# A change to a kernel

A Trainium2 kernel in raw Bass. Each change is traced through the code before it is run; then its result is given, and at the end why.

## The inputs

From the reference program:

~~~python
D_MODEL = 1024
BATCH = 1
SEQ = 256
DEPTH = 2
CHUNK = 64
EPS = 1e-6
SGU_BLOCK = 128
SGU_GROUPS = 8
SGU_WIDTH = D_MODEL // 2
SGU_GDIM = SGU_WIDTH // SGU_GROUPS
GDN_HEADS = 4
GDN_DK = 128
GDN_DV = 128
GDN_CONV = 4
GDN_QK = GDN_HEADS * GDN_DK
GDN_V = GDN_HEADS * GDN_DV
CONV_CH = 2 * GDN_QK + GDN_V
IN_EVEN = 2 * SGU_WIDTH + CONV_CH + GDN_V + 2 * GDN_HEADS
SPLITS_EVEN = (SGU_WIDTH, 2 * SGU_WIDTH, 2 * SGU_WIDTH + CONV_CH,
               2 * SGU_WIDTH + CONV_CH + GDN_V, 2 * SGU_WIDTH + CONV_CH + GDN_V + GDN_HEADS)
MIX_EVEN = SGU_WIDTH + GDN_V
SB_HEADS = 16
SB_DIM = D_MODEL // SB_HEADS
SB_BLOCK = 128
D_FF = 2816
N_EXPERTS = 8
TOP_K = 2
N_EVEN = (DEPTH + 1) // 2
N_ODD = DEPTH // 2
kernel_name = 'hybrid_sgu_gdn_stickbreak_moe_trunk'
~~~

The reference program's inputs, by name, type and shape:

~~~text
x: float32 [1, 256, 1024]
e_norm1: float32 [1, 1024]
e_w_in: float32 [1, 1024, 3080]
e_sgu_ln_g: float32 [1, 512]
e_sgu_ln_b: float32 [1, 512]
e_sgu_w: float32 [1, 8, 128, 128]
e_sgu_b: float32 [1, 8, 128]
e_conv_w: float32 [1, 4, 1536]
e_a_log: float32 [1, 4]
e_dt_bias: float32 [1, 4]
e_o_norm: float32 [1, 128]
e_w_out: float32 [1, 1024, 1024]
e_norm2: float32 [1, 1024]
e_ffn_w1: float32 [1, 1024, 2816]
e_ffn_w3: float32 [1, 1024, 2816]
e_ffn_w2: float32 [1, 2816, 1024]
o_norm1: float32 [1, 1024]
o_w_qkv: float32 [1, 1024, 3072]
o_w_out: float32 [1, 1024, 1024]
o_norm2: float32 [1, 1024]
o_router: float32 [1, 1024, 8]
o_moe_w1: float32 [1, 8, 1024, 2816]
o_moe_w3: float32 [1, 8, 1024, 2816]
o_moe_w2: float32 [1, 8, 2816, 1024]
final_norm: float32 [1024]
~~~

## The kernel

This version passes the check below. Parts that the changes do not touch are left out, as marked.

~~~python
import math
from contextlib import ExitStack
import concourse.bass as bass
from concourse import mybir
F32 = mybir.dt.float32
F32R = mybir.dt.float32r
I32 = mybir.dt.int32
ALU = mybir.AluOpType
ACT = mybir.ActivationFunctionType
AX = mybir.AxisListType
P = 128
EPS = 1e-6
EXP_LN = "natural_log_exp_and_others"
def trunk(nc, x, e_norm1, e_w_in, e_sgu_ln_g, e_sgu_ln_b, e_sgu_w, e_sgu_b, e_conv_w, e_a_log,
          e_dt_bias, e_o_norm, e_w_out, e_norm2, e_ffn_w1, e_ffn_w3, e_ffn_w2, o_norm1, o_w_qkv,
          o_w_out, o_norm2, o_router, o_moe_w1, o_moe_w3, o_moe_w2, final_norm, out):
    SEQ, D = x.shape[1], x.shape[2]
    TILES, DC = SEQ // P, D // P
# ... lines 19 to 25 left out
    CH = 64
    NCH = SEQ // CH
    U = H * TILES
    SB_H, SB_D = 16, 64
    FF = e_ffn_w1.shape[2]
    FC = FF // P
    NE = o_router.shape[2]
    CW = 256
    SLOTS = P
    NB = SEQ // SLOTS
    NK = NB * NE
    assert TILES == 2 and DC == 8 and DK == P and U == 8 and FC == 22
    LEVELS = 6
    assert 2 ** LEVELS == CH
# ... lines 40 to 45 stand in the diff
    A_QKV = A_FFN + PER
    A_WO = A_QKV + N_QKV
    A_MOE = A_WO + N_OUT
    assert PER % RING == 0 and PER % SPLITS == 0 and FG == 11
    HC = DC // 2
# ... lines 51 to 57 left out
    ALL_PARTS, HEAD, REST = range(PER), range(2), range(2, PER)
    SCAT_BANKS = (6, 7, 2, 6)
    def slot_of(i):
        return i % R_EVEN if i < A_FFN else (i - A_FFN) % RING
# ... lines 62 to 77 left out
    with ExitStack() as ctx:
        def sb(name, shape, dt=F32, stack=ctx):
            return stack.enter_context(nc.sbuf_tensor(name, shape, dt))
        def sem(name):
            return ctx.enter_context(nc.semaphore(name))
# ... lines 83 to 94 left out
        before = sb("before", [P, P])
# ... lines 96 to 99 left out
        stat = sb("stat", [P, 5, 6])
# ... lines 101 to 108 left out
        eps_col, one_col, qscale_col = const[:, 0:1], const[:, 1:2], const[:, 2:3]
# ... lines 110 to 141 left out
        w_router = sb("w_router", [P, DC, NE])
        wr_hi = sb("wr_hi", [P, DC, NE], F32R)
        wr_lo = sb("wr_lo", [P, DC, NE], F32R)
        odd = ExitStack()
        NZ = 384
        qT = sb("qT", [P, DC, SEQ], stack=odd)
        kT = sb("kT", [P, DC, SEQ], stack=odd)
        sp_m = sb("sp_m", [P, 2, NZ], stack=odd)
        att = sb("att", [P, 2, NZ], stack=odd)
        odd.close()
        lg = level[:, :, :].rearrange("p a b -> p (a b)").rearrange("p (a n) -> p a n", a=2)
        w_log = gain[:, 0, 0:2 * NZ].rearrange("p (a n) -> p a n", a=2)
        v_att = xn
# ... lines 155 to 161 left out
        y_exp = sb("y_exp", [SLOTS, D])
# ... lines 163 to 167 left out
        router_end = 3 * TILES * NE * NE
        li = y_exp[0:1, router_end:router_end + 5 * NE].rearrange("p (a b) -> p a b", a=5)
        li3 = y_exp[0:1, router_end + 5 * NE:router_end + 13 * NE].rearrange("p (a b) -> p a b", a=8)
        item_f = y_exp[0:1, router_end + 13 * NE:router_end + 16 * NE].rearrange("p (a b) -> p a b", a=3)
        item_i = sb("item_i", [1, 3, 8], I32)
# ... lines 173 to 180 stand in the diff
        pool_own, act_own, vec_own = sem("pool_own"), sem("act_own"), sem("vec_own")
        consts_ready, pads_ready, ident_ready = sem("consts_ready"), sem("pads_ready"), sem("ident_ready")
        h_ready, rinv_ready, xn_ready, xnT_done = sem("h_ready"), sem("rinv_ready"), sem("xn_ready"), sem("xnT_done")
        xh_ready, xl_ready, yh_ready, yl_ready = sem("xh_ready"), sem("xl_ready"), sem("yh_ready"), sem("yl_ready")
        bah_ready, bal_ready, wrh_ready, wrl_ready = (
            sem(n) for n in ("bah_ready", "bal_ready", "wrh_ready", "wrl_ready"))
        act_evac, oh_hi = sem("act_evac"), sem("oh_hi")
        rows_done, colt_ready, ba_done = sem("rows_done"), sem("colt_ready"), sem("ba_done")
        wsT_done, wsT_ready = sem("wsT_done"), sem("wsT_ready")
        ba_sb, gb_act, gb_vec, g_ready = sem("ba_sb"), sem("gb_act"), sem("gb_vec"), sem("g_ready")
        conv_done, silu_even = sem("conv_done"), sem("silu_even")
        gc_done, gc_sb, row_done, exp_row_ready = sem("gc_done"), sem("gc_sb"), sem("row_done"), sem("exp_row_ready")
        gcols_act, kbe_scale = sem("gcols_act"), sem("kbe_scale")
        sq_ready, l2_done, rn_ready, qk_ready = sem("sq_ready"), sem("l2_done"), sem("rn_ready"), sem("qk_ready")
        kb_ready, gam_arg, gam_exp, kk_done, attn_ready, lt_ready = (
            sem(n) for n in ("kb_ready", "gam_arg", "gam_exp", "kk_done", "attn_ready", "lt_ready"))
        qd_ready, turn_done, vb_ready, kbe_ready, kd_ready = (
            sem(n) for n in ("qd_ready", "turn_done", "vb_ready", "kbe_ready", "kd_ready"))
        t_done, t_ready, x_done, x_ready, xt_done, xt_ready = (
            sem(n) for n in ("t_done", "t_ready", "x_done", "x_ready", "xt_done", "xt_ready"))
        sol_done, sol_u, sol_w = sem("sol_done"), sem("sol_u"), sem("sol_w")
        ws_done, vnew_ready, o_done, o_sb, st_done, st_ready = (
            sem(n) for n in ("ws_done", "vnew_ready", "o_done", "o_sb", "st_done", "st_ready"))
        osq_ready, on_done, on_ready, yb_ready = sem("osq_ready"), sem("on_done"), sem("on_ready"), sem("yb_ready")
        gelu_v, ln_var, ln_rstd, v_ready, mix_done, ya_ready = (
            sem(n) for n in ("gelu_v", "ln_var", "ln_rstd", "v_ready", "mix_done", "ya_ready"))
        silu_done, act_ready, hT_done, hTh_ready, hTl_ready = (
            sem(n) for n in ("silu_done", "act_ready", "hT_done", "hTh_ready", "hTl_ready"))
        z_done, log_ready, sp_ready, w_ready, spm_ready = (
            sem(n) for n in ("z_done", "log_ready", "sp_ready", "w_ready", "spm_ready"))
        after_done, la_ready, att_exp, att_ready, oh_done, oh_ready = (
            sem(n) for n in ("after_done", "la_ready", "att_exp", "att_ready", "oh_done", "oh_ready"))
        lgt_done, r_exp, r_d, sel_ready, pos_done, table_ready, items_ready = (
            sem(n) for n in ("lgt_done", "r_exp", "r_d", "sel_ready", "pos_done", "table_ready", "items_ready"))
        prep_col, prep_done, gather_done, back_done, xgh_ready, xgl_ready, back_ready = (
            sem(n) for n in ("prep_col", "prep_done", "gather_done", "back_done", "xgh_ready", "xgl_ready", "back_ready"))
        y_act, y_vec, scat_done, scat_added = sem("y_act"), sem("y_vec"), sem("scat_done"), sem("scat_added")
        out_ready, out_sem = sem("out_ready"), sem("out_sem")
        block = ctx.enter_context(nc.Block())
        def used(eng, i, n=None):
            eng.wait_ge(piece_used, i + 1 if n is None else n * PER + (i + 1))
        def count(n, per, c):
            return c if n is None else n * per + c
        def product(pe, o, a_hi, a_lo, b_hi, b_lo, first, last):
            pe.matmul(o, a_hi, b_hi, start=first, stop=False)
            pe.matmul(o, a_hi, b_lo, start=False, stop=False)
# ... lines 227 to 233 stand in the diff
                for m in range(2):
                    src = w[m * HC * P:(m + 1) * HC * P, c0:c0 + CW].rearrange("(c p) n -> p c n", p=P)
                    sp.dma_start(dst[:, m * HC:(m + 1) * HC, :], src).then_inc(ring_in[slots[i]], 16)
            def item_sources(p, w1, w3, w2):
                kind, g, half = ITEM[p]
                if kind == "up":
                    rows, cs = slice(half * HC * P, (half + 1) * HC * P), slice(g * CW, (g + 1) * CW)
                    return [(m, w, rows, cs) for m, w in enumerate((w1, w3))]
                return [(m, w2, slice((2 * g + m) * P, (2 * g + m + 1) * P), slice(0, D)) for m in range(2)]
            def destination(i, p, m):
# ... lines 244 to 246 left out
                return t[:, m * D:(m + 1) * D]
            for i in range(A_MOE):
                last = before_it(i)
                if last is not None:
                    sp.wait_ge(lo_done, last + 1)
                elif i >= A_FFN:
                    used(sp, A_FFN - 1)
                if A_FFN <= i < A_QKV:
                    for m, w, rows, cs in item_sources(i - A_FFN, e_ffn_w1, e_ffn_w3, e_ffn_w2):
                        src = w[0, rows, cs]
                        if ITEM[i - A_FFN][0] == "up":
                            src = src.rearrange("(c p) n -> p c n", p=P)
                        sp.dma_start(destination(i, i - A_FFN, m), src).then_inc(ring_in[slots[i]], 16)
                else:
                    load_projection(i)
            def load_item(n, e):
                for p in range(PER):
                    i = A_MOE + p
                    need = before_it(i) + 1 if isinstance(n, int) and n == 0 else sp.snap(n * PER + (A_MOE + p - RING + 1))
                    sp.wait_ge(lo_done, need)
                    for m, w, rows, cs in item_sources(p, o_moe_w1, o_moe_w3, o_moe_w2):
                        src = w[0][bass.ds(e, 1), rows, cs]
                        if ITEM[p][0] == "up":
                            src = src.rearrange("e (c p) n -> p (e c) n", p=P)
                        else:
                            src = src.rearrange("e p d -> p (e d)")
                        sp.dma_start(destination(i, p, m), src).then_inc(ring_in[slots[i]], 16)
            with sp.Fori(0, NE) as e:
                load_item(e, e)
            sp.wait_ge(items_ready, 1)
# ... lines 277 to 281 left out
            for t in range(TILES):
                sp.wait_ge(out_ready, t + 1)
                sp.dma_start(out[0, t * P:(t + 1) * P, :], xn[:, t, :]).then_inc(out_sem, 16)
            sp.wait_ge(out_sem, 16 * TILES)
        @block.gpsimd
        def _(pool):
            own = [0]
            def after(ins):
                own[0] += 1
                ins.then_inc(pool_own, 1)
                pool.wait_ge(pool_own, own[0])
# ... lines 293 to 334 left out
            pool.drain().then_inc(consts_ready, 1)
            w = e_sgu_w[0].rearrange("g t s -> t g s")
            pool.dma_start(ws_raw[0:CH, :, 0:CH], w[0:CH, :, 0:CH]).then_inc(ld_ws, 16)
            pool.dma_start(ws_raw[CH:P, :, :], w[CH:P]).then_inc(ld_ws, 16)
            pool.dma_start(ln_g, e_sgu_ln_g[0].partition_broadcast(P)).then_inc(ld_lng, 16)
            pool.dma_start(ln_b, e_sgu_ln_b[0].partition_broadcast(P)).then_inc(ld_lng, 16)
            for m in range(2):
                b = e_sgu_b[0].rearrange("(c m) t -> m c t", m=2)[m].partition_broadcast(CH)
                pool.dma_start(sgu_bias[m * CH:(m + 1) * CH, :, :], b).then_inc(ld_bias, 16)
# ... lines 344 to 347 left out
            pool.dma_start(w_router[:, :, :], o_router[0].rearrange("(c p) e -> p c e", p=P)).then_inc(ld_wr, 16)
# ... lines 349 to 351 left out
            def mask_sp(i):
                pool.wait_ge(sp_ready, i + 1)
                pool.tensor_tensor(diag(sp_m[:, i % 2]), diag(sp_m[:, i % 2]), mask2, ALU.mult).then_inc(spm_ready, 1)
# ... lines 355 to 357 left out
            for i in range(SB_H + 1):
                if i < SB_H:
# ... lines 360 to 362 left out
            pool.wait_ge(att_exp, SB_H)
            gain_load(4, final_norm)
        @block.scalar
        def _(act):
            own = [0]
            def after(ins):
# ... lines 369 to 383 stand in the diff
                        act.activation(x_hi[:, 2 * b:2 * b + 2, :], ps[:, b, :].rearrange("p (c n) -> p c n", c=2),
                                       ACT.Copy).then_inc(xh_ready, 1)
            def split_hi(i, n=None):
                if n is None:
                    act.wait_ge(ring_in[slots[i]], arrivals(i))
                    if i >= SPLITS:
                        used(act, i - SPLITS)
                else:
                    act.wait_ge(ring_in[slots[i]], n * PER_SLOT + arrivals(i))
                    used(act, i - SPLITS, n)
                act.activation(w_hi[i % SPLITS][:, :], ring[slots[i]][:, :], ACT.Copy).then_inc(hi_done, 1)
            act.wait_ge(vec_own, 1)
            act.preload_act_table_set(EXP_LN)
            norm(0)
            act.wait_ge(ld_ba, 16)
            act.activation(ba_hi[:, :, :], w_ba[:, :, :], ACT.Copy).then_inc(bah_ready, 1)
# ... lines 400 to 402 left out
            act.activation(small[:, 1], ba[:, :, 0:H], ACT.Exp, scale=-1.0).then_inc(gb_act, 1)
            act.wait_ge(ld_small, 32)
            act.activation(small[:, 2, 0, :], small[:, 0, 1, :], ACT.Exp).then_inc(gb_act, 1)
            act.wait_ge(gb_vec, 1)
            after(act.activation(small[:, 5], small[:, 4], ACT.Exp, scale=-1.0))
            act.activation(small[:, 6], small[:, 5], ACT.Ln, bias=one_col).then_inc(gb_act, 1)
            act.preload_act_table(ACT.Silu)
            def copy_conv(i):
# ... lines 411 to 413 left out
                act.activation(conv_in[:, 2 * i:2 * i + 2, KCONV - 1:], ps[:, i % 4, :].rearrange("p (c n) -> p c n", c=2),
                               ACT.Copy).then_inc(act_evac, 1)
# ... lines 416 to 424 left out
            for i in (6, 7):
                used(act, i)
                act.activation(yT[:, 4 + 2 * (i - 6):6 + 2 * (i - 6), :], ps[:, i % 4, :].rearrange("p (c n) -> p c n", c=2),
                               ACT.Silu).then_inc(act_evac, 1)
# ... lines 429 to 463 left out
            for u in range(U):
                hd, t = u // TILES, u % TILES
                act.activation(kd[:, u, :], two(0)[:, u * P:(u + 1) * P], ACT.Copy,
                               scale=small[:, 12, t, hd:hd + 1]).then_inc(kd_ready, 1)
            act.wait_ge(kbe_scale, 1)
            for u in range(U):
                hd, t = u // TILES, u % TILES
                act.activation(kbe[:, u, :], two(0)[:, u * P:(u + 1) * P], ACT.Copy,
                               scale=small[:, 13, t, hd:hd + 1]).then_inc(kbe_ready, 1)
            act.wait_ge(sol_done, 1)
            act.activation(w_solT.rearrange("p u n -> p (u n)"), two(4), ACT.Copy).then_inc(sol_w, 1)
            act.wait_ge(ya_ready, 1)
            act.activation(x_hi[:, 0:4, :], yT[:, 0:4, :], ACT.Copy).then_inc(yh_ready, 1)
            for c in range(NCH):
                act.wait_ge(o_done, c + 1)
                act.activation(oT[:, :, c * CH:(c + 1) * CH], ps[:, (7, 3)[c % 2], 0:H * CH].rearrange("p (h n) -> p h n", h=H),
                               ACT.Copy).then_inc(o_sb, 1)
# ... lines 481 to 484 left out
            act.activation(rn[:, H:2 * H, :], rn[:, H:2 * H, :], ACT.Exp, scale=-0.5).then_inc(on_ready, 1)
            act.wait_ge(yb_ready, 1)
            act.activation(x_hi[:, 4:8, :], yT[:, 4:8, :], ACT.Copy).then_inc(yh_ready, 1)
# ... lines 488 to 491 left out
            def ffn(tiles, first, unit0, group0, ahead, n=None, parts=ALL_PARTS, extra={}):
                def silu(g):
                    used(act, first + at_up(g, 1), n)
                    for t in range(tiles):
                        bank = 4 + (tiles * g + t) % (tiles + 1)
                        if tiles * g + t >= 1 or n is not None:
                            act.wait_ge(act_ready, count(n, FG, unit0 + tiles * (g - 1) + t + 1))
                        act.activation(silu_s[:, t, :], ps[:, bank, 0:CW], ACT.Silu).then_inc(silu_done, 1)
                def turned(g):
                    act.wait_ge(hT_done, count(n, FG, group0 + g + 1))
                    if g >= 2:
                        used(act, first + at_down(g - 2), n)
                    act.activation(hT_hi[:, g % 2, :, 0:tiles * P], ps[:, 7 if tiles == 2 else 3, 0:2 * tiles * P].rearrange(
                        "p (j n) -> p j n", j=2), ACT.Copy).then_inc(hTh_ready, 1)
                for p in parts:
                    kind, g, half = ITEM[p]
                    if kind == "up" and half == 1:
                        silu(g)
                    if kind == "up" and half == 0 and g >= 1:
                        turned(g - 1)
                    if p in extra:
                        extra[p]()
                    if p + SPLITS < PER + ahead:
                        split_hi(first + p + SPLITS, n)
# ... lines 516 to 542 stand in the diff
                act.wait_ge(la_ready, i + 1)
# ... lines 544 to 560 stand in the diff
            split_hi(A_MOE + 2)
            act.wait_ge(r_d, 1)
            act.activation(r_small[:, 1], r_small[:, 0], ACT.Exp).then_inc(r_exp, 1)
            act.preload_act_table(ACT.Silu)
            def evac_y(n):
                used(act, A_MOE + PER - 1, n)
                act.activation(y_exp[:, 512:D], ps[0:SLOTS, 1, :], ACT.Copy).then_inc(y_act, 1)
            def evac_xg(k):
                act.wait_ge(gather_done, k + 1)
                for b in range(2):
                    act.activation(x_hi[:, 4 * b:4 * b + 4, 0:SLOTS], ps[:, 6 + b, :].rearrange("p (c n) -> p c n", c=4),
                                   ACT.Copy).then_inc(xgh_ready, 1)
# ... lines 573 to 579 left out
            expert(0, SPLITS, HEAD)
            with act.Fori(0, NE - 1) as n:
                expert(n, SPLITS, REST)
                expert(n + 1, SPLITS, HEAD)
# ... lines 584 to 586 left out
            with act.If(n_more > 0):
                with act.Fori(0, n_more) as it:
                    for p in range(SPLITS):
                        split_hi(A_MOE + p, it + NE)
                    evac_xg(it + NE)
                    expert(it + NE, 0, ALL_PARTS)
            act.preload_act_table_set(EXP_LN)
            norm(4, False)
        @block.tensor
# ... lines 596 to 610 stand in the diff
                pe.wait_ge(lo_done, i + 1)
                return [w[i % SPLITS][:, :].rearrange("p (c n) -> p c n", c=DC) for w in (w_hi, w_lo)]
            def project_T(i, bank):
                hi, lo = piece(i)
                for m in range(2):
                    ms = slice(m * P, (m + 1) * P)
                    for c in range(DC):
                        last = product(pe, ps[:, bank, m * SEQ:(m + 1) * SEQ], hi[:, c, ms], lo[:, c, ms], x_hi[:, c, :],
                                       x_lo[:, c, :], c == 0, c == DC - 1)
                last.then_inc(piece_used, 1)
            def project_N(i, bank):
                hi, lo = piece(i)
                for t in range(TILES):
                    tok = slice(t * P, (t + 1) * P)
                    for c in range(DC):
                        last = product(pe, ps[:, bank, t * CW:(t + 1) * CW], x_hi[:, c, tok], x_lo[:, c, tok], hi[:, c, :],
                                       lo[:, c, :], c == 0, c == DC - 1)
                last.then_inc(piece_used, 1)
# ... lines 629 to 638 left out
            pe.wait_ge(ld_rows, 32)
# ... lines 640 to 643 left out
            pe.wait_ge(ld_ws, 32)
# ... lines 645 to 647 left out
            def decay_rows():
# ... lines 649 to 653 left out
                mm(ps[:, 6, U:2 * U], blk_ones[:, :], g, start=True, stop=True).then_inc(gc_done, 1)
# ... lines 655 to 744 left out
            for c in range(NCH):
                t, p0 = c // 2, (c % 2) * CH
                rows, tok = slice(p0, p0 + CH), slice(c * CH, (c + 1) * CH)
# ... lines 748 to 775 left out
            def ffn(tiles, first, unit0, group0, x, n=None, between=None, parts=ALL_PARTS):
# ... lines 777 to 815 left out
                for p in parts:
# ... lines 817 to 821 left out
                    else:
                        if g == FG - 1:
                            if between is not None:
                                between()
                            turn(g)
                        down(g)
            norm_turn(1)
            x_columns(1)
# ... lines 830 to 849 stand in the diff
                pe.wait_ge(spm_ready, i + 1)
                if i >= 3:
                    pe.wait_ge(la_ready, i - 2)
                o = ps[:, 3 + i % 3]
                mm(o[:, 0:2 * P], neg_after[:, :], sp_m[:, i % 2, 0:2 * P], start=True, stop=True)
                mm(o[:, 2 * P:NZ], neg_after[:, :], sp_m[:, i % 2, 2 * P:NZ], start=True, stop=False)
# ... lines 856 to 861 stand in the diff
                o = ps[(i % 2) * SB_D:(i % 2 + 1) * SB_D, 6 + pr % 2]
                mm(o[:, 0:P], v_att[:, 0, i * SB_D:(i + 1) * SB_D], att[:, i % 2, 0:P], start=True, stop=True)
                mm(o[:, P:2 * P], v_att[:, 0, i * SB_D:(i + 1) * SB_D], att[:, i % 2, 2 * P:NZ], start=True, stop=False)
                mm(o[:, P:2 * P], v_att[:, 1, i * SB_D:(i + 1) * SB_D], att[:, i % 2, P:2 * P], start=False, stop=True)\
# ... lines 866 to 878 stand in the diff
            norm_turn(3)
            x_columns(3)
            pe.wait_ge(wrl_ready, 1)
            narrow(ps[:, 6], wr_hi, wr_lo).then_inc(lgt_done, 1)
            pe.wait_ge(sel_ready, 1)
            o = ps[:, 7]
            mm(o[:, 0:NE], before[:, :], r2[:, 3, 0, :], start=True, stop=True)
            mm(o[:, NE:2 * NE], before[:, :], r2[:, 3, 1, :], start=True, stop=False)
            mm(o[:, NE:2 * NE], ones[:, :], r2[:, 3, 0, :], start=False, stop=True)
            mm(o[:, 2 * NE:3 * NE], ones[:, :], r2[:, 3, 0, :], start=True, stop=False)
            mm(o[:, 2 * NE:3 * NE], ones[:, :], r2[:, 3, 1, :], start=False, stop=True).then_inc(pos_done, 1)
# ... lines 890 to 905 left out
            def scatter(n):
# ... lines 907 to 909 left out
                for m in range(4):
                    t, hf = m // 2, m % 2
# ... lines 912 to 938 left out
        def _(vec):
            own = [0]
            def after(ins):
                own[0] += 1
                ins.then_inc(vec_own, 1)
                vec.wait_ge(vec_own, own[0])
            tt, ts, stt = vec.tensor_tensor, vec.tensor_scalar, vec.scalar_tensor_tensor
# ... lines 946 to 957 stand in the diff
                        cs = slice(2 * b, 2 * b + 2)
                        tt(x_lo[:, cs, :], ps[:, b, :].rearrange("p (c n) -> p c n", c=2), x_hi[:, cs, :].bitcast(F32),
                           ALU.subtract).then_inc(xl_ready, 1)
            def split_lo(i, n=None):
# ... lines 962 to 968 stand in the diff
            for i in range(SPLITS):
                split_lo(i)
            vec.wait_ge(rows_done, 1)
            vec.tensor_copy(colt[:, 0:KCONV * CONV_C + 1], ps[:, 6, 0:KCONV * CONV_C + 1]).then_inc(colt_ready, 1)
# ... lines 973 to 975 left out
            vec.wait_ge(ld_small, 32)
            after(tt(small[:, 14], ba[:, :, H:2 * H], small[:, 0, 0, :].unsqueeze(1).to_broadcast([P, TILES, H]), ALU.add))
            stt(small[:, 4], small[:, 14], -1.0, small[:, 14], ALU.mult, ALU.max).then_inc(gb_vec, 1)
            vec.wait_ge(gb_act, 1)
            after(ts(small[:, 1], small[:, 1], 1.0, None, ALU.add))
            after(vec.reciprocal(small[:, 3], small[:, 1]))
            vec.wait_ge(gb_act, 3)
            after(stt(small[:, 15], small[:, 14], 0.0, small[:, 6], ALU.max, ALU.add))
            stt(small[:, 7], small[:, 15], -1.0, small[:, 2, 0, :].unsqueeze(1).to_broadcast([P, TILES, H]),
# ... lines 985 to 988 left out
            def conv(i):
                vec.wait_ge(act_evac, i + 1)
                for k in range(KCONV):
                    for c in (2 * i, 2 * i + 1):
                        w = colt[:, k * CONV_C + c:k * CONV_C + c + 1]
                        src = conv_in[:, c, k:k + SEQ]
                        if k == 0:
                            ins = ts(qkvT[:, c, :], src, w, None, ALU.mult)
                        else:
                            ins = stt(qkvT[:, c, :], src, w, qkvT[:, c, :], ALU.mult, ALU.add)
# ... lines 999 to 1002 left out
                ins.then_inc(conv_done, 1)
# ... lines 1004 to 1009 left out
            tt(small[:, 11], small[:, 9], small[:, 8], ALU.subtract).then_inc(gc_sb, 1)
# ... lines 1011 to 1015 left out
            for u in range(U):
                hd, t = u // TILES, u % TILES
                ts(gam[:, u, :], two(4)[:, u * P:(u + 1) * P], small[:, 8, t, hd:hd + 1], 0.0,
                   ALU.subtract, ALU.min).then_inc(gam_arg, 1)
# ... lines 1020 to 1067 left out
            for k in range(LEVELS):
                for hf in range(2):
                    us = slice(4 * hf, 4 * hf + 4)
                    vec.wait_ge(t_done, 2 * k + hf + 1)
                    tt(inv_t[:, us, :], ps[:, 4 + hf, :].rearrange("p (u n) -> p u n", u=4), units4(level[:, k, :]),
                       ALU.mult).then_inc(t_ready, 1)
                for hf in range(2):
                    us = slice(4 * hf, 4 * hf + 4)
                    if k < LEVELS - 1:
                        vec.wait_ge(x_done, 2 * k + hf + 1)
                        tt(inv_x[:, us, :], inv_x[:, us, :] if k else units4(ident[:, :]),
                           ps[:, 6 + hf, :].rearrange("p (u n) -> p u n", u=4), ALU.subtract).then_inc(x_ready, 1)
                    vec.wait_ge(xt_done, 2 * k + hf + 1)
                    tt(inv_xt[:, us, :], inv_xt[:, us, :] if k else units4(ident[:, :]),
                       ps[:, 2 + hf, :].rearrange("p (u n) -> p u n", u=4), ALU.subtract).then_inc(xt_ready, 1)
# ... lines 1083 to 1089 left out
            for c in range(NCH):
                t, p0 = c // 2, (c % 2) * CH
                rows = slice(p0, p0 + CH)
# ... lines 1093 to 1096 left out
                else:
                    vec.wait_ge(ws_done, c)
                    tt(vn, u4, ps[rows, 6, :].rearrange("p (h n) -> p h n", h=H), ALU.subtract).then_inc(vnew_ready, 1)
                if c < NCH - 1:
# ... lines 1101 to 1103 left out
                    else:
                        vec.wait_ge(o_done, c + 1)
                        for hd in range(H):
                            ins = stt(state[:, hd, :], state[:, hd, :], exp_row[:, hd, t, p0 + CH - 1:p0 + CH],
                                      ps[:, 2, hd * P:(hd + 1) * P], ALU.mult, ALU.add)
                        ins.then_inc(st_ready, 1)
            vec.wait_ge(yh_ready, 1)
            tt(x_lo[:, 0:4, :], yT[:, 0:4, :], x_hi[:, 0:4, :].bitcast(F32), ALU.subtract).then_inc(yl_ready, 1)
            vec.wait_ge(on_ready, 1)
            fo = oT.rearrange("p a b -> p (a b)")
            after(stt(fo, fo, colt[:, KCONV * CONV_C:KCONV * CONV_C + 1], rn[:, H:2 * H, :].rearrange("p a b -> p (a b)"),
                      ALU.mult, ALU.mult))
            yb = yT[:, 4:8, :].rearrange("p a b -> p (a b)")
            tt(yb, fo, yb, ALU.mult).then_inc(yb_ready, 1)
            vec.wait_ge(yh_ready, 2)
# ... lines 1119 to 1128 stand in the diff
                    split_lo(15 + i)
            norm(1)
            split_lo(18)
            def ffn(tiles, first, unit0, group0, ahead, n=None, parts=ALL_PARTS, extra={}):
                def multiply(g):
                    for t in range(tiles):
                        bank = 4 + (tiles * g + t) % (tiles + 1)
                        vec.wait_ge(silu_done, count(n, FG, unit0 + tiles * g + t + 1))
                        if t == 0 and g >= 2:
                            vec.wait_ge(hT_done, count(n, FG, group0 + g - 1))
                        tt(h_act[:, g % 2, t, :], silu_s[:, t, :], ps[:, bank, CW:2 * CW], ALU.mult).then_inc(act_ready, 1)
                def turned(g):
                    vec.wait_ge(hTh_ready, count(n, FG, group0 + g + 1))
                    tt(hT_lo[:, g % 2, :, 0:tiles * P], ps[:, 7 if tiles == 2 else 3, 0:2 * tiles * P].rearrange("p (j n) -> p j n", j=2),
                       hT_hi[:, g % 2, :, 0:tiles * P].bitcast(F32), ALU.subtract).then_inc(hTl_ready, 1)
                for p in parts:
                    kind, g, half = ITEM[p]
                    if kind == "up" and half == 1:
                        multiply(g)
                    if kind == "up" and half == 0 and g >= 1:
                        turned(g - 1)
                    if p in extra:
                        extra[p]()
                    if p + SPLITS < PER + ahead:
# ... lines 1153 to 1178 stand in the diff
                tt(w_log[:, i % 2], w_log[:, i % 2], ps[:, 3 + i % 3, 0:NZ], ALU.add).then_inc(la_ready, 1)
# ... lines 1180 to 1193 stand in the diff
                    split_lo(A_WO + i + SPLITS)
            norm(3)
            split_lo(A_MOE + 2)
            vec.wait_ge(lgt_done, 1)
            after(vec.tensor_copy(logits[:, :, :].rearrange("p t e -> p (t e)"), ps[:, 6, 0:TILES * NE]))
# ... lines 1199 to 1216 left out
            tt(r2[:, 3], r2[:, 1], r2[:, 2], ALU.add).then_inc(sel_ready, 1)
# ... lines 1218 to 1220 left out
            vec.tensor_reduce(r_small[:, 0], r2[:, 4], AX.X, ALU.add).then_inc(r_d, 1)
# ... lines 1222 to 1255 left out
            def evac_xg(k):
                for b in range(2):
                    vec.wait_ge(xgh_ready, k * 2 + (b + 1))
                    cs = slice(4 * b, 4 * b + 4)
                    tt(x_lo[:, cs, 0:SLOTS], ps[:, 6 + b, :].rearrange("p (c n) -> p c n", c=4), x_hi[:, cs, 0:SLOTS].bitcast(F32),
                       ALU.subtract).then_inc(xgl_ready, 1)
# ... lines 1262 to 1267 left out
            def add_item(n, parts=range(4)):
                for m in parts:
                    t, hf = m // 2, m % 2
                    cs = slice(hf * 512, (hf + 1) * 512)
                    vec.wait_ge(scat_done, n * 4 + (m + 1))
                    tt(h[:, t, cs], h[:, t, cs], ps[:, SCAT_BANKS[m], :], ALU.add).then_inc(scat_added, 1)
# ... lines 1274 to 1286 left out
            with vec.Fori(0, NE - 1) as n:
                prep(n + 1, n + 1)
                expert(n, SPLITS, REST)
                expert(n + 1, SPLITS, HEAD, lambda: add_item(n, range(3)))
# ... lines 1291 to 1296 left out
            with vec.If(n_more > 0):
                with vec.Fori(0, n_more) as it:
                    k = vec.value_load(item_i[0:1, 1, bass.ds(it, 1)], min_val=0, max_val=NK - 1)
                    prep(it + NE, k)
                    for p in range(SPLITS):
                        split_lo(A_MOE + p, it + NE)
                    evac_xg(it + NE)
                    evac_back(it + NE)
# ... lines 1305 to 1311 stand in the diff
        'o_w_out', 'o_norm2', 'o_router', 'o_moe_w1', 'o_moe_w3', 'o_moe_w2', 'final_norm']
_OUTS = [((1, 256, 1024), 'float32')]
def kernel(**inputs):
    import numpy as _np
# ... lines 1316 to 1331 left out
~~~

## The check

Each version is built for the chip and then run in the instruction-level simulator with its race detector on. The run must end, and the outputs must be finite and agree with the reference within bounds. A version can fail by a data race, a semaphore race, a deadlock, NaN or inf, wrong values, a read of memory that it has not written, or a refusal by the build. The simulator fills memory that was never written with NaN and refuses most reads of bytes that still belong to an earlier tile. The race detector takes semaphore waits and drains, with what follows from them, as order. Queue order serves between TensorE's matmuls and transposes, except in the row-tile case below; on another engine it does not order a compute instruction's write after an earlier compute instruction's read, whatever the distance. It also counts as data races, when nothing orders them, two engines on one PSUM bank and 32-partition quadrant, reads included; two matmuls from different row tiles of one tiling mode into one bank and quadrant; and two Pool instructions in which different Q7 cores both read or both write the same 16 partitions, the cores being counted from each operand's start partition. A wait on an engine's compute instruction covers its earlier compute instructions. Most reads of SBUF or PSUM bytes last written under another tensor's name are refused, padding included.

## Change 1, to the kernel above

~~~diff
--- before.py
+++ after.py
@@ -40,6 +40,7 @@
     QKV0, GATE0, BA0 = 2 * SGU_W, 2 * SGU_W + CONV_C * P, e_w_in.shape[2] - 2 * H
     R_EVEN, RING, SPLITS = 5, 11, 3
     N_IN, N_OUT, N_QKV = 12, D // CW, 3 * D // CW
+    N_QK = 2 * D // CW
     FG = FF // CW
     PER = 3 * FG
     A_OUT, A_FFN = N_IN, N_IN + N_OUT
@@ -173,8 +174,9 @@
         ps = ctx.enter_context(nc.psum_tensor("ps", [P, 8, 512], F32))
         def two(b):
             return ps[:, b:b + 2, :].rearrange("p b n -> p (b n)")
-        ld_x, ld_ba, ld_small, ld_rows, ld_ws, ld_lng, ld_bias, ld_wr = (
-            sem(n) for n in ("ld_x", "ld_ba", "ld_small", "ld_rows", "ld_ws", "ld_lng", "ld_bias", "ld_wr"))
+        ld_ba, ld_small, ld_rows, ld_ws, ld_lng, ld_bias, ld_wr = (
+            sem(n) for n in ("ld_ba", "ld_small", "ld_rows", "ld_ws", "ld_lng", "ld_bias", "ld_wr"))
+        ld_x = [sem("ld_x0"), sem("ld_x1")]
         ld_gain = [sem("ld_gain0"), sem("ld_gain1")]
         ring_in = [sem(f"ring_in{i}") for i in range(RING)]
         hi_done, lo_done, piece_used = sem("hi_done"), sem("lo_done"), sem("piece_used")
@@ -227,7 +229,8 @@
             return pe.matmul(o, a_lo, b_hi, start=False, stop=last)
         @block.sync
         def _(sp):
-            sp.dma_start(h[:, :, :], x[0].rearrange("(t p) d -> p t d", p=P)).then_inc(ld_x, 16)
+            for t in range(TILES):
+                sp.dma_start(h[:, t, :], x[0, t * P:(t + 1) * P, :]).then_inc(ld_x[t], 16)
             def load_projection(i):
                 w, c0 = projection(i)
                 dst = ring[slots[i]][:, :].rearrange("p (c n) -> p c n", c=DC)
@@ -369,15 +372,17 @@
                 own[0] += 1
                 ins.then_inc(act_own, 1)
                 act.wait_ge(act_own, own[0])
-            def norm(k, transposed=True):
+            def norm(k, transposed=True, between=None):
                 for t in range(TILES):
                     if k:
-                        act.wait_ge(h_ready, k)
+                        act.wait_ge(h_ready, TILES * (k - 1) + t + 1)
                     else:
-                        act.wait_ge(ld_x, 16)
+                        act.wait_ge(ld_x[t], 16)
                     after(act.activation(xn[:, t, :], h[:, t, :], ACT.Square, accum_out=stat[:, k, t:t + 1]))
-                after(act.activation(stat[:, k, 2:4], stat[:, k, 0:2], ACT.Ln, scale=1.0 / D, bias=eps_col))
-                act.activation(stat[:, k, 4:6], stat[:, k, 2:4], ACT.Exp, scale=-0.5).then_inc(rinv_ready, 1)
+                    after(act.activation(stat[:, k, 2 + t:3 + t], stat[:, k, t:t + 1], ACT.Ln, scale=1.0 / D, bias=eps_col))
+                    act.activation(stat[:, k, 4 + t:5 + t], stat[:, k, 2 + t:3 + t], ACT.Exp, scale=-0.5).then_inc(rinv_ready, 1)
+                if between is not None:
+                    between()
                 if transposed:
                     for b in range(4):
                         act.wait_ge(xnT_done, 4 * k + b + 1)
@@ -516,27 +521,23 @@
                     if p == PER - 2:
                         turned(FG - 1)
             act.preload_act_table(ACT.Silu)
-            ffn(TILES, A_FFN, 0, 0, SPLITS)
+            ffn(TILES, A_FFN, 0, 0, SPLITS - 1)
             act.preload_act_table_set(EXP_LN)
-            norm(2)
-            for i in range(N_QKV):
+            norm(2, between=lambda: split_hi(A_QKV + SPLITS - 1))
+            for i in range(N_QK):
                 used(act, A_QKV + i)
                 src = ps[:, i % 4, :].rearrange("p (c n) -> p c n", c=2)
                 if i < 4:
                     ins = act.activation(qT[:, 2 * i:2 * i + 2, :], src, ACT.Copy, scale=float(SB_D) ** -0.5)
-                elif i < 8:
+                else:
                     ins = act.activation(kT[:, 2 * i - 8:2 * i - 6, :], src, ACT.Copy)
-                else:
-                    ins = act.activation(v_att[:, :, (i - 8) * CW:(i - 7) * CW], src, ACT.Copy)
                 ins.then_inc(act_evac, 1)
                 split_hi(A_QKV + i + SPLITS)
-            act.wait_ge(ld_wr, 16)
-            act.activation(wr_hi[:, :, :], w_router[:, :, :], ACT.Copy).then_inc(wrh_ready, 1)
             def log_part(i):
                 act.wait_ge(z_done, i + 1)
                 if i >= 2:
                     act.wait_ge(w_ready, i - 1)
-                after(act.activation(lg[:, i % 2], ps[:, i % 3, 0:NZ], ACT.Abs))
+                after(act.activation(lg[:, i % 2], ps[:, i % 2, 0:NZ], ACT.Abs))
                 after(act.activation(lg[:, i % 2], lg[:, i % 2], ACT.Exp, scale=-1.0))
                 act.activation(lg[:, i % 2], lg[:, i % 2], ACT.Ln, bias=one_col).then_inc(log_ready, 1)
             def att_part(i):
@@ -544,17 +545,28 @@
                 if i >= 2:
                     act.wait_ge(oh_done, i - 1)
                 act.activation(att[:, i % 2], w_log[:, i % 2], ACT.Exp).then_inc(att_exp, 1)
+            def evac_v(j):
+                used(act, A_QKV + N_QK + j)
+                act.activation(v_att[:, :, j * CW:(j + 1) * CW], ps[:, 2, :].rearrange("p (t n) -> p t n", t=TILES),
+                               ACT.Copy).then_inc(act_evac, 1)
+                split_hi(A_QKV + N_QK + j + SPLITS)
             def head_hi(pr):
                 act.wait_ge(oh_done, 2 * pr + 2)
+                if pr == 0:
+                    used(act, A_WO - 1)
                 act.activation(x_hi[:, pr, :], ps[:, 6 + pr % 2, 0:SEQ], ACT.Copy).then_inc(oh_hi, 1)
-            for i in range(SB_H + 1):
+            for i in range(SB_H + 2):
                 if i < SB_H:
                     log_part(i)
-                if i >= 1:
-                    att_part(i - 1)
-                if i >= 4 and i % 2 == 0:
-                    head_hi(i // 2 - 2)
+                if i >= 2:
+                    att_part(i - 2)
+                if 1 <= i <= N_QKV - N_QK:
+                    evac_v(i - 1)
+                if i >= 5 and i % 2 == 1:
+                    head_hi((i - 5) // 2)
             head_hi(SB_H // 2 - 1)
+            act.wait_ge(ld_wr, 16)
+            act.activation(wr_hi[:, :, :], w_router[:, :, :], ACT.Copy).then_inc(wrh_ready, 1)
             for i in range(A_MOE - 1, A_MOE + 2):
                 split_hi(i)
             norm(3)
@@ -596,15 +608,16 @@
         def _(pe):
             mm = pe.matmul
             def norm_turn(k):
-                pe.wait_ge(xn_ready, TILES * (k + 1))
                 if k == 0:
                     pe.wait_ge(ident_ready, 1)
-                for b in range(4):
-                    for c in (2 * b, 2 * b + 1):
-                        for t in range(TILES):
+                for t in range(TILES):
+                    pe.wait_ge(xn_ready, TILES * k + t + 1)
+                    for b in range(4):
+                        for c in (2 * b, 2 * b + 1):
                             at = (c % 2) * SEQ + t * P
                             last = pe.transpose(ps[:, b, at:at + P], xn[:, t, c * P:(c + 1) * P], ident[:, :])
-                    last.then_inc(xnT_done, 1)
+                        if t == TILES - 1:
+                            last.then_inc(xnT_done, 1)
             def x_columns(k):
                 pe.wait_ge(xl_ready, 4 * (k + 1))
             def piece(i, **dims):
@@ -830,20 +843,17 @@
             ffn(TILES, A_FFN, 0, 0, (x_hi, x_lo))
             norm_turn(2)
             x_columns(2)
-            for i in range(N_QKV):
+            for i in range(N_QK):
                 if i >= 4:
                     pe.wait_ge(act_evac, 12 + i - 3)
-                if i < 8:
-                    project_T(A_QKV + i, i % 4)
-                else:
-                    project_N(A_QKV + i, i % 4)
-            pe.wait_ge(act_evac, 12 + N_QKV)
+                project_T(A_QKV + i, i % 4)
+            pe.wait_ge(act_evac, 12 + N_QK)
             def scores(i):
                 rows = slice((i % 2) * SB_D, (i % 2 + 1) * SB_D)
-                if i >= 3:
-                    pe.wait_ge(w_ready, i - 2)
+                if i >= 2:
+                    pe.wait_ge(w_ready, i - 1)
                 for b, (s, t) in enumerate(((0, 0), (1, 1), (0, 1))):
-                    last = mm(ps[:, i % 3, b * P:(b + 1) * P], kT[rows, i // 2, s * P:(s + 1) * P],
+                    last = mm(ps[:, i % 2, b * P:(b + 1) * P], kT[rows, i // 2, s * P:(s + 1) * P],
                               qT[rows, i // 2, t * P:(t + 1) * P], start=True, stop=True)
                 last.then_inc(z_done, 1)
             def sums_after(i):
@@ -856,6 +866,7 @@
                 mm(o[:, 2 * P:NZ], neg_ones[:, :], sp_m[:, i % 2, P:2 * P], start=False, stop=True).then_inc(after_done, 1)
             def head_o(i):
                 pe.wait_ge(att_ready, i + 1)
+                pe.wait_ge(act_evac, 12 + N_QK + i // (CW // SB_D) + 1)
                 pr = i // 2
                 if pr >= 2:
                     pe.wait_ge(oh_ready, pr - 1)
@@ -866,13 +877,17 @@
                     .then_inc(oh_done, 1)
             scores(0)
             scores(1)
-            for i in range(SB_H + 1):
+            for i in range(SB_H + 2):
                 if i + 2 < SB_H:
                     scores(i + 2)
+                if i < N_QKV - N_QK:
+                    if i:
+                        pe.wait_ge(act_evac, 12 + N_QK + i)
+                    project_N(A_QKV + N_QK + i, 2)
                 if i < SB_H:
                     sums_after(i)
-                if i >= 1:
-                    head_o(i - 1)
+                if i >= 2:
+                    head_o(i - 2)
             pe.wait_ge(oh_ready, SB_H // 2)
             for i in range(A_WO, A_MOE):
                 project_N(i, (i - A_WO) % 4)
@@ -946,12 +961,14 @@
             vec.memset(eps_col, EPS)
             vec.memset(one_col, 1.0)
             after(vec.memset(qscale_col, -0.5 * math.log(DK)))
-            def norm(k, last=False):
-                vec.wait_ge(rinv_ready, k + 1)
+            def norm(k, last=False, between=None):
                 vec.wait_ge(ld_gain[k % 2], 16 * (k // 2 + 1))
                 for t in range(TILES):
+                    vec.wait_ge(rinv_ready, TILES * k + t + 1)
                     stt(xn[:, t, :], h[:, t, :], stat[:, k, 4 + t:5 + t], gain[:, k % 2, :], ALU.mult, ALU.mult)\
                         .then_inc(out_ready if last else xn_ready, 1)
+                if between is not None:
+                    between()
                 if not last:
                     for b in range(4):
                         vec.wait_ge(xh_ready, 4 * k + b + 1)
@@ -962,7 +979,8 @@
                 vec.wait_ge(hi_done, count(n, PER, i + 1))
                 tt(w_lo[i % SPLITS][:, :], ring[slots[i]][:, :], w_hi[i % SPLITS][:, :].bitcast(F32),
                    ALU.subtract).then_inc(lo_done, 1)
-            vec.wait_ge(ld_x, 16)
+            for t in range(TILES):
+                vec.wait_ge(ld_x[t], 16)
             norm(0)
             vec.wait_ge(bah_ready, 1)
             tt(ba_lo[:, :, :], w_ba[:, :, :], ba_hi[:, :, :].bitcast(F32), ALU.subtract).then_inc(bal_ready, 1)
@@ -1119,10 +1137,11 @@
             tt(x_lo[:, 4:8, :], yT[:, 4:8, :], x_hi[:, 4:8, :].bitcast(F32), ALU.subtract).then_inc(yl_ready, 1)
             def add_project(i, base, last_inc):
                 used(vec, base + i)
-                ins = tt(h[:, :, i * CW:(i + 1) * CW], h[:, :, i * CW:(i + 1) * CW],
-                         ps[:, i % 4, :].rearrange("p (t n) -> p t n", t=TILES), ALU.add)
-                if last_inc:
-                    ins.then_inc(h_ready, 1)
+                for t in range(TILES):
+                    ins = tt(h[:, t, i * CW:(i + 1) * CW], h[:, t, i * CW:(i + 1) * CW],
+                             ps[:, i % 4, t * CW:(t + 1) * CW], ALU.add)
+                    if last_inc:
+                        ins.then_inc(h_ready, 1)
             for i in range(N_OUT):
                 add_project(i, A_OUT, i == N_OUT - 1)
                 if i < 3:
@@ -1153,26 +1172,25 @@
                         split_lo(first + p + SPLITS, n)
                     if p == PER - 2:
                         turned(FG - 1)
-            ffn(TILES, A_FFN, 0, 0, SPLITS)
+            ffn(TILES, A_FFN, 0, 0, SPLITS - 1)
             used(vec, A_QKV - 1)
             for m in range(4):
                 t, hf = m // 2, m % 2
                 cs = slice(hf * 512, (hf + 1) * 512)
                 ins = tt(h[:, t, cs], h[:, t, cs], ps[:, m, :], ALU.add)
-            ins.then_inc(h_ready, 1)
-            norm(2)
-            for i in range(A_QKV + SPLITS, A_WO + SPLITS):
+                if hf:
+                    ins.then_inc(h_ready, 1)
+            norm(2, between=lambda: split_lo(A_QKV + SPLITS - 1))
+            for i in range(A_QKV + SPLITS, A_QKV + N_QK + SPLITS):
                 split_lo(i)
-            vec.wait_ge(wrh_ready, 1)
-            tt(wr_lo[:, :, :], w_router[:, :, :], wr_hi[:, :, :].bitcast(F32), ALU.subtract).then_inc(wrl_ready, 1)
             def softplus(i):
                 vec.wait_ge(log_ready, i + 1)
                 if i >= 2:
                     vec.wait_ge(after_done, i - 1)
                 if i >= 2:
                     vec.wait_ge(att_exp, i - 1)
-                stt(sp_m[:, i % 2], ps[:, i % 3, 0:NZ], 0.0, lg[:, i % 2], ALU.max, ALU.add).then_inc(sp_ready, 1)
-                stt(w_log[:, i % 2], ps[:, i % 3, 0:NZ], 0.0, lg[:, i % 2], ALU.min, ALU.subtract).then_inc(w_ready, 1)
+                stt(sp_m[:, i % 2], ps[:, i % 2, 0:NZ], 0.0, lg[:, i % 2], ALU.max, ALU.add).then_inc(sp_ready, 1)
+                stt(w_log[:, i % 2], ps[:, i % 2, 0:NZ], 0.0, lg[:, i % 2], ALU.min, ALU.subtract).then_inc(w_ready, 1)
             def log_att(i):
                 vec.wait_ge(after_done, i + 1)
                 vec.wait_ge(w_ready, i + 1)
@@ -1180,14 +1198,18 @@
             def head_out(pr):
                 vec.wait_ge(oh_hi, pr + 1)
                 tt(x_lo[:, pr, :], ps[:, 6 + pr % 2, 0:SEQ], x_hi[:, pr, :].bitcast(F32), ALU.subtract).then_inc(oh_ready, 1)
-            for i in range(SB_H + 1):
+            for i in range(SB_H + 2):
                 if i < SB_H:
                     softplus(i)
-                if i >= 1:
+                if 1 <= i <= SB_H:
                     log_att(i - 1)
-                if i >= 4 and i % 2 == 0:
-                    head_out(i // 2 - 2)
+                if 1 <= i <= N_QKV - N_QK:
+                    split_lo(A_QKV + N_QK + i - 1 + SPLITS)
+                if i >= 5 and i % 2 == 1:
+                    head_out((i - 5) // 2)
             head_out(SB_H // 2 - 1)
+            vec.wait_ge(wrh_ready, 1)
+            tt(wr_lo[:, :, :], w_router[:, :, :], wr_hi[:, :, :].bitcast(F32), ALU.subtract).then_inc(wrl_ready, 1)
             for i in range(N_OUT):
                 add_project(i, A_WO, i == N_OUT - 1)
                 if i < 3:
@@ -1305,7 +1327,7 @@
                     expert(it + NE, 0, ALL_PARTS)
                     add_item(it + NE)
             vec.wait_ge(items_ready, 1)
-            vec.drain().then_inc(h_ready, 1)
+            vec.drain().then_inc(h_ready, TILES)
             norm(4, True)
 _INS = ['x', 'e_norm1', 'e_w_in', 'e_sgu_ln_g', 'e_sgu_ln_b', 'e_sgu_w', 'e_sgu_b', 'e_conv_w', 'e_a_log',
         'e_dt_bias', 'e_o_norm', 'e_w_out', 'e_norm2', 'e_ffn_w1', 'e_ffn_w3', 'e_ffn_w2', 'o_norm1', 'o_w_qkv',
~~~

### Trace

1. Hunks, in order.
 - `N_QK = 2 * D // CW` = 8.
 - `ld_x` becomes two semaphores, and the `h` load becomes two DMAs.
 - ACT `norm`: per-tile Square, Ln and Exp; `rinv_ready` rises once per tile; `between` hook; `h_ready` waited per tile.
 - ACT: the even layer's FFN `ahead` drops to `SPLITS - 1`; in the odd layer, QKV loop runs 8 trips; `log_part` reads bank `i % 2`; new `evac_v` from bank 2; `att_part` lags by two; `head_hi` moves to odd trips; `wr_hi` moves later.
 - PE: `norm_turn` tile-outer; 8 `project_T`; scores in banks 0 and 1; V projections in bank 2 inside the head loop; `head_o` lags by two.
 - DVE: `norm` waits per tile; `add_project` is two instructions; `h_ready` twice per layer; splits moved; `head_out` moved; `wr_lo` later; final drain adds `TILES`.

2. `h` load. ACT waits `ld_x[t]` ≥ 16 before reading `h[:, t, :]`, and DVE waits both semaphores before `norm(0)`. One DMA per semaphore, so each full 16 belongs to one transfer, which is what the Trainium skill's DMA page asks of transfers in flight. Only one semaphore is added.

3. `h_ready` counts. Norm k tile t waits `TILES * (k - 1) + t + 1`.
 - First output projection: the last `add_project` increments for t=0 and t=1, giving 1 and 2; norm 1 waits 1 and 2.
 - After the FFN, `if hf` fires at m=1 and m=3: 3 and 4; norm 2 waits 3 and 4.
 - A_WO: 5 and 6; norm 3 waits those.
 - The drain adds 2, reaching 8; norm 4 waits 7 and 8.
 Does value 1 prove all of tile 0? Earlier column blocks for tile 0 precede it on DVE, and a wait covers earlier instructions. The tile 1 add still running touches other bytes. An increment of 2 on a drain is unusual: the Trainium skill's overview lists compute increments as 1, while its DMA page describes larger ones only for DMAs. No printed builder rule refuses it, so a small doubt remains.

4. `stat` and `rinv_ready`. Square and Ln each go through `after`, so Ln reads a finished column and Exp reads a finished column. Exp for tile t gives `rinv_ready` = 2k+t+1, the value DVE waits for. Tile 1's Square writes `xn[:, 1, :]` while DVE writes `xn[:, 0, :]`: disjoint. DVE's overwrite of tile t follows the waited Square. DVE's read of `h` after its own adds is ordered through `h_ready`, ACT, `rinv_ready`.

5. `norm_turn`. PE starts tile 0 into banks 0 to 3 at `xn_ready` 2k+1, perhaps while DVE still normalises tile 1. Is any engine still reading those banks? DVE's PSUM adds precede its tile 0 `stt`, so `xn_ready` covers them; ACT's earlier PSUM reads precede the `rinv_ready` that the `stt` waited for. `xnT_done` rises only after t=1 of bank b, with both column blocks and both tiles written. Later transposes go to other banks. Each output column block is still written once.

6. Splits. ACT FFN with ahead 2 ends at piece A_QKV+1; `between` makes A_QKV+2; the eight trips make +3 to +10; `evac_v(0..3)` makes +11 to +14 = A_WO+2; the existing loop begins at `A_MOE - 1` = A_WO+3. DVE: +1, +2, then `range(A_QKV + 3, A_QKV + 11)`, then trips 1 to 4 give +11 to +14, then `A_WO + i + SPLITS` from A_WO+3. The sequences match, so `hi_done` and `lo_done` keep their meaning. `split_hi(A_QKV+2)` waits for use of A_QKV-1, which PE reaches before `norm_turn(2)`. No cycle.

7. V projection and bank 2. PE waits `act_evac` 12+8 = 20 before the loop, so all project_T banks are evacuated. Trip 0 projects piece +8 into bank 2; trip 1 waits 21, given by `evac_v(0)` at ACT trip 1, which waits for piece +8; trip 3 waits 23 and needs piece +11, split at ACT and DVE trip 1. Source view [P,2,256] matches `v_att[:, :, j * CW:(j + 1) * CW]`. `v_att` is `xn`: the write waits for a projection issued after PE's transposes of it. `head_o(i)` waits 20+i//4+1: head 0 waits 21, head 7 waits 22, head 15 waits 24; each 256-column chunk holds four heads, so the bytes exist.

8. `x_hi` overwritten too early? `head_hi(0)` adds `used(act, A_WO - 1)`, the last V projection (PE trip 3). `head_out` waits `oh_hi`, so `x_lo` inherits that order.

9. Score banks. `scores(i)` writes bank `i % 2` after `w_ready` ≥ i-1, so softplus(i-2)'s two reads are finished, and ACT's Abs came before those by `log_ready`. Could row tiles mix in one bank? Even heads use rows 0–63 and bank 0; odd heads use rows 64–127 and bank 1. Parities agree; earlier full-row writes are separated by the `act_evac` wait. `sums_after` uses 3 to 5, `head_o` 6 and 7: nothing meets bank 2.

10. Deadlock with the longer lag, at trip i. Softplus(i) needs `att_exp` ≥ i-1, made by `att_part(i-2)` in ACT trip i. That needs `la_ready` ≥ i-1 from `log_att(i-2)` in DVE trip i-1, which needs `sums_after(i-2)` in PE trip i-2. `att_part(i-2)` also needs `oh_done` ≥ i-3, namely `head_o(i-4)` in PE trip i-2. That head needs Pool's mask of head i-4, exponentiated in ACT trip i-2. PE trip i needs softplus(i) for `scores(i + 2)`; softplus(i) rests on ACT trip i, which needs only scores(i) from PE trip i-2. All point backwards.
 Pool's attention-mask lines are left out; its loop of `SB_H + 1` trips suggests masking head i-1 after `mask_sp(i)`. That waits for ACT trip i+1, whose inputs need DVE trip i and PE trip i-1, resting on `mask_sp(i-1)`, already issued. No cycle is visible.

11. Buffer reuse. `w_log[:, i % 2]` waits for att_part(i-2); `att[:, i % 2]` waits for head_o(i-2); `sp_m` waits for sums_after(i-2); `lg` waits for softplus(i-2). Output banks: `head_o(4)` waits `oh_ready` 1, from DVE trip 5 and ACT trip 5, after `head_o(1)` in PE trip 3, earlier than PE trip 6. Odd trips 5 to 17 cover pairs 0 to 6, then pair 7 follows.

12. Tail. `wr_hi` follows `head_hi(7)` and `wr_lo` follows `head_out(7)`; PE waits `wrl_ready` only after `norm_turn(3)`. ACT and DVE take them in the same relative order, and the Pool load is issued before the mask loop. A_WO projections reuse bank 2 after `oh_ready` 8, well after evac_v(3). Lines left out could still count `h_ready` or `rinv_ready`; none printed does.

13. No fault was found. The riskiest new access is `head_hi(0)` overwriting `x_hi` while V projections still read it, closed by `used(act, A_WO - 1)`; next is early transposition, closed by `xn_ready` standing after the PSUM adds. The forecast is a pass, with doubt left for the drain's increment of two and the unseen counts.

Verdict before the run: it passes the check (chance of passing: 87 in 100).

### Result

The version passed the check.

## Why change 1 passed

A near version failed with a semaphore race:

~~~text
SemaphoreRace: Activation (I-1124) waits for semaphore $100 ld_x >= 16, which can be met by SP (I-52) (incremented it to 16) and also by SP (I-53) (incremented it to 32): on hardware the wait may pass after either.
~~~

From that version to this one:

~~~diff
--- before.py
+++ after.py
@@ -175,6 +175,7 @@
         def two(b):
             return ps[:, b:b + 2, :].rearrange("p b n -> p (b n)")
-        ld_x, ld_ba, ld_small, ld_rows, ld_ws, ld_lng, ld_bias, ld_wr = (
-            sem(n) for n in ("ld_x", "ld_ba", "ld_small", "ld_rows", "ld_ws", "ld_lng", "ld_bias", "ld_wr"))
+        ld_ba, ld_small, ld_rows, ld_ws, ld_lng, ld_bias, ld_wr = (
+            sem(n) for n in ("ld_ba", "ld_small", "ld_rows", "ld_ws", "ld_lng", "ld_bias", "ld_wr"))
+        ld_x = [sem("ld_x0"), sem("ld_x1")]
         ld_gain = [sem("ld_gain0"), sem("ld_gain1")]
         ring_in = [sem(f"ring_in{i}") for i in range(RING)]
@@ -230,5 +231,5 @@
         def _(sp):
             for t in range(TILES):
-                sp.dma_start(h[:, t, :], x[0, t * P:(t + 1) * P, :]).then_inc(ld_x, 16)
+                sp.dma_start(h[:, t, :], x[0, t * P:(t + 1) * P, :]).then_inc(ld_x[t], 16)
             def load_projection(i):
                 w, c0 = projection(i)
@@ -377,5 +378,5 @@
                         act.wait_ge(h_ready, TILES * (k - 1) + t + 1)
                     else:
-                        act.wait_ge(ld_x, 16 * (t + 1))
+                        act.wait_ge(ld_x[t], 16)
                     after(act.activation(xn[:, t, :], h[:, t, :], ACT.Square, accum_out=stat[:, k, t:t + 1]))
                     after(act.activation(stat[:, k, 2 + t:3 + t], stat[:, k, t:t + 1], ACT.Ln, scale=1.0 / D, bias=eps_col))
@@ -979,5 +980,6 @@
                 tt(w_lo[i % SPLITS][:, :], ring[slots[i]][:, :], w_hi[i % SPLITS][:, :].bitcast(F32),
                    ALU.subtract).then_inc(lo_done, 1)
-            vec.wait_ge(ld_x, 16 * TILES)
+            for t in range(TILES):
+                vec.wait_ge(ld_x[t], 16)
             norm(0)
             vec.wait_ge(bah_ready, 1)
~~~

The easiest place to break was the input load, now two DMAs, one per tile, with ACT starting on tile 0 alone. The deciding rule is in the Trainium skill's DMA page and in the message: when two DMAs in flight share a semaphore, a wait that counts only one of them can be met by the later one's engine completions before the earlier has landed, so a transfer waited for alone while the other is in flight needs its own.

In the near version both DMAs incremented one `ld_x`, and ACT waited `act.wait_ge(ld_x, 16 * (t + 1))`. For t = 0 that is 16, which the message says I-52 (to 16) or I-53 (to 32) can meet. ACT could then square `h[:, 0, :]` before tile 0 had landed. The DVE wait for 32 needs both transfers, so it was not the ambiguous one.

This version declares `ld_x = [sem("ld_x0"), sem("ld_x1")]`, increments `ld_x[t]` and waits `act.wait_ge(ld_x[t], 16)`. Each 16 now belongs to one transfer. The kernel before the change used a single DMA on `ld_x`, so its wait for 16 was unambiguous. Neither version is shown run on a chip.

The trace in hindsight. The forecast was right; step 2 decided it, closing the load with "One DMA per semaphore".

Step 10 is false in "which needs only scores(i)": ACT trip i also waits `w_ready` ≥ i-1 in `log_part(i)`, and `la_ready` ≥ i-1 and `oh_done` ≥ i-3 in `att_part(i-2)`, whose `att_exp` softplus(i) needs, as the step's own opening says. These come from PE trips up to i-2 and DVE trips up to i-1, so its direction holds. Step 1's "`h_ready` twice per layer" is also wrong: `h_ready` rises by two at each residual add, and the even layer has two of them, so four in that layer, as step 3 counts.

Step 10's Pool order was a guess on left-out lines, and step 12 left unseen counts open. The pass does not confirm the guessed order, but it shows that the simulator met no deadlock and no wrong count there, and that the build and simulator accept the drain's `then_inc(h_ready, TILES)` questioned in step 3.

To carry over. When one DMA load is split into several so that a consumer can start on the first part, check that each transfer waited for alone while others are in flight has its own semaphore, since a wait for 16 on a shared one does not show which transfer has landed.
